# Attention phase of the hybrid layer: forget-gate bias strips loaded by DMA, new order of value columns, residual halves by accumulating DMA

A Trainium2 kernel in Tile, reviewed for correctness before it was run.

## The reference

~~~python
import math
import jax, jax.numpy as jnp
from jax import lax
import numpy as np
D_MODEL = 1024
BATCH = 1
SEQ = 512
DEPTH = 1
HEAD_DIM = 64
N_HEADS_FOX = 8
N_HEADS_DSA = 8
N_IDX_HEADS = 8
IDX_DIM = 64
TOPK_MAX = 256
Q_BLOCK = 128
N_BUCKETS = 32
MAX_DISTANCE = 128
D_FF = 2816
EPS = 1e-6
NEG_INF = -1e30
FOX_W = N_HEADS_FOX * HEAD_DIM
DSA_W = N_HEADS_DSA * HEAD_DIM
IDX_Q_W = N_IDX_HEADS * IDX_DIM
IN_SPLITS = (FOX_W, FOX_W, FOX_W, N_HEADS_FOX,
             DSA_W, HEAD_DIM, HEAD_DIM,
             IDX_Q_W, IDX_DIM, N_IDX_HEADS,
             D_MODEL, D_MODEL)
IN_WIDTH = 3 * FOX_W + N_HEADS_FOX + DSA_W + 2 * HEAD_DIM + IDX_Q_W + IDX_DIM + N_IDX_HEADS + 2 * D_MODEL
kernel_name = "hybrid_fox_dsa_macaron_gated"
def rms_norm(x, g):
    xf = x.astype(jnp.float32)
    y = xf * lax.rsqrt(jnp.mean(xf * xf, axis=-1, keepdims=True) + EPS)
    return (y * g.astype(jnp.float32)).astype(x.dtype)
def swiglu_ffn(x, g, w_gate, w_up, w_down):
    h = rms_norm(x, g)
    return (jax.nn.silu(h @ w_gate) * (h @ w_up)) @ w_down
def t5_causal_bucket(rel):
    max_exact = N_BUCKETS // 2
    relf = jnp.maximum(rel, 1).astype(jnp.float32)
    large = max_exact + (jnp.log(relf / max_exact) / math.log(MAX_DISTANCE / max_exact)
                         * (N_BUCKETS - max_exact)).astype(jnp.int32)
    large = jnp.minimum(large, N_BUCKETS - 1)
    return jnp.where(rel < max_exact, rel, large)
def split_columns(z):
    outs, off = [], 0
    for w in IN_SPLITS:
        outs.append(z[..., off:off + w])
        off += w
    return outs
def fox_attention(q, k, v, log_f):
    S = q.shape[1]
    cum = jnp.cumsum(log_f, axis=1).transpose(0, 2, 1)
    scale = HEAD_DIM ** -0.5
    outs = []
    for start in range(0, S, Q_BLOCK):
        end = start + Q_BLOCK
        logits = jnp.einsum('bqhd,bkhd->bhqk', q[:, start:end], k[:, :end]).astype(jnp.float32) * scale
        logits = logits + cum[:, :, start:end, None] - cum[:, :, None, :end]
        qpos = jnp.arange(start, end)[:, None]
        kpos = jnp.arange(end)[None, :]
        logits = jnp.where(kpos <= qpos, logits, NEG_INF)
        p = jax.nn.softmax(logits, axis=-1).astype(v.dtype)
        outs.append(jnp.einsum('bhqk,bkhd->bqhd', p, v[:, :end]))
    return jnp.concatenate(outs, axis=1)
def dsa_attention(q, k, v, q_idx, k_idx, w_idx, rel_bias):
    S = q.shape[1]
    topk = min(TOPK_MAX, S // 4)
    scale = HEAD_DIM ** -0.5
    idx_scale = IDX_DIM ** -0.5
    w = w_idx.astype(jnp.float32) * (N_IDX_HEADS ** -0.5)
    gather = jax.vmap(lambda arr, ind: arr[ind])
    outs = []
    for start in range(0, S, Q_BLOCK):
        end = start + Q_BLOCK
        n_keys = min(S, max(end, topk))
        qpos = jnp.arange(start, end)
        kpos = jnp.arange(n_keys)
        causal = kpos[None, :] <= qpos[:, None]
        s_idx = jax.nn.relu(jnp.einsum('bqhd,bkd->bqhk', q_idx[:, start:end],
                                       k_idx[:, :n_keys]).astype(jnp.float32) * idx_scale)
        score = jnp.einsum('bqhk,bqh->bqk', s_idx, w[:, start:end])
        score = jnp.where(causal[None], score, NEG_INF)
        _, sel = lax.top_k(score, topk)
        valid = sel <= qpos[None, :, None]
        k_sel = gather(k, sel)
        v_sel = gather(v, sel)
        logits = jnp.einsum('bqhd,bqkd->bhqk', q[:, start:end], k_sel).astype(jnp.float32) * scale
        bucket = t5_causal_bucket(jnp.maximum(qpos[None, :, None] - sel, 0))
        bias = rel_bias.astype(jnp.float32)[bucket]
        logits = logits + bias.transpose(0, 3, 1, 2)
        logits = jnp.where(valid[:, None], logits, NEG_INF)
        p = jax.nn.softmax(logits, axis=-1).astype(v.dtype)
        outs.append(jnp.einsum('bhqk,bqkd->bqhd', p, v_sel))
    return jnp.concatenate(outs, axis=1)
def setup_inputs(seed: int = 0) -> dict:
    key = jax.random.key(seed)
    ks = jax.random.split(key, 24)
    f32 = jnp.float32
    def dense(k, fan_in, fan_out):
        return jax.random.normal(k, (fan_in, fan_out), f32) * fan_in ** -0.5
    def gain(k, n):
        return 1.0 + 0.02 * jax.random.normal(k, (n,), f32)
    return {
        "x": jax.random.normal(ks[0], (BATCH, SEQ, D_MODEL), f32),
        "ffn1_norm": gain(ks[1], D_MODEL),
        "ffn1_w_gate": dense(ks[2], D_MODEL, D_FF),
        "ffn1_w_up": dense(ks[3], D_MODEL, D_FF),
        "ffn1_w_down": dense(ks[4], D_FF, D_MODEL),
        "mix_norm": gain(ks[5], D_MODEL),
        "w_in": dense(ks[6], D_MODEL, IN_WIDTH),
        "b_forget": 1.0 + 0.1 * jax.random.normal(ks[7], (N_HEADS_FOX,), f32),
        "fox_q_norm": gain(ks[8], HEAD_DIM),
        "fox_k_norm": gain(ks[9], HEAD_DIM),
        "dsa_q_norm": gain(ks[10], HEAD_DIM),
        "dsa_k_norm": gain(ks[11], HEAD_DIM),
        "rel_bias": 0.5 * jax.random.normal(ks[12], (N_BUCKETS, N_HEADS_DSA), f32),
        "w_branch_a": dense(ks[13], FOX_W, D_MODEL),
        "w_branch_b": dense(ks[14], DSA_W, D_MODEL),
        "w_out": dense(ks[15], D_MODEL, D_MODEL),
        "ffn2_norm": gain(ks[16], D_MODEL),
        "ffn2_w_gate": dense(ks[17], D_MODEL, D_FF),
        "ffn2_w_up": dense(ks[18], D_MODEL, D_FF),
        "ffn2_w_down": dense(ks[19], D_FF, D_MODEL),
    }
def reference(x, ffn1_norm, ffn1_w_gate, ffn1_w_up, ffn1_w_down, mix_norm, w_in, b_forget,
              fox_q_norm, fox_k_norm, dsa_q_norm, dsa_k_norm, rel_bias,
              w_branch_a, w_branch_b, w_out, ffn2_norm, ffn2_w_gate, ffn2_w_up, ffn2_w_down):
    B, S, _ = x.shape
    for _layer in range(DEPTH):
        x = x + 0.5 * swiglu_ffn(x, ffn1_norm, ffn1_w_gate, ffn1_w_up, ffn1_w_down)
        h = rms_norm(x, mix_norm)
        (fq, fk, fv, ff, dq, dk, dv, iq, ik, iw, ga, gb) = split_columns(h @ w_in)
        fq = rms_norm(fq.reshape(B, S, N_HEADS_FOX, HEAD_DIM), fox_q_norm)
        fk = rms_norm(fk.reshape(B, S, N_HEADS_FOX, HEAD_DIM), fox_k_norm)
        fv = fv.reshape(B, S, N_HEADS_FOX, HEAD_DIM)
        log_f = jax.nn.log_sigmoid((ff + b_forget).astype(jnp.float32))
        o_a = fox_attention(fq, fk, fv, log_f).reshape(B, S, FOX_W)
        dq = rms_norm(dq.reshape(B, S, N_HEADS_DSA, HEAD_DIM), dsa_q_norm)
        dk = rms_norm(dk, dsa_k_norm)
        iq = iq.reshape(B, S, N_IDX_HEADS, IDX_DIM)
        o_b = dsa_attention(dq, dk, dv, iq, ik, iw, rel_bias).reshape(B, S, DSA_W)
        merged = jax.nn.sigmoid(ga) * (o_a @ w_branch_a) + jax.nn.sigmoid(gb) * (o_b @ w_branch_b)
        x = x + merged @ w_out
        x = x + 0.5 * swiglu_ffn(x, ffn2_norm, ffn2_w_gate, ffn2_w_up, ffn2_w_down)
    return x
_drawn_inputs = setup_inputs
def setup_inputs(seed=0):
    import zlib
    import numpy as np
    out = dict(_drawn_inputs(seed))
    spreads = {}
    factors = {'ffn1_norm': 4.753,
     'mix_norm': 4.041,
     'b_forget': 4.808,
     'fox_q_norm': 8.0,
     'fox_k_norm': 8.0,
     'dsa_q_norm': 8.0,
     'dsa_k_norm': 8.0,
     'ffn2_norm': 7.522,
     'rel_bias': 3.072}
    for name, (base, spread) in spreads.items():
        noise = np.random.default_rng([zlib.crc32(name.encode()), seed]).standard_normal(out[name].shape)
        drawn = base * np.exp(spread * noise) if base else spread * noise
        out[name] = __import__('jax').numpy.asarray(drawn.astype(out[name].dtype))
    for name, factor in factors.items():
        out[name] = (out[name] * factor).astype(out[name].dtype)
    return out
~~~

## The kernel before

This version passed the check below.

Parts that the change does not touch are left out, as marked.

~~~python
from contextlib import ExitStack, nullcontext
from collections import deque
from itertools import chain, cycle
import numpy as np
import concourse.bass as bass
import concourse.tile as tile
from concourse import mybir
from concourse.masks import make_identity
from concourse._compat import with_exitstack
F32 = mybir.dt.float32
F32R = mybir.dt.float32r
AF = mybir.ActivationFunctionType
OP = mybir.AluOpType
AX = mybir.AxisListType
PSUM = bass.MemoryType.PSUM
P = 128
T = 512
NT = T // P
D = 1024
KD = D // P
DFF = 2816
KF = DFF // P
FILL = (2.1, 2.3, 2.0, 2.0, 1.7, 1.7, 1.7, 1.7, 2.0, 2.0, 1.9, 1.9, 1.9, 1.9, 2.0, 2.2)
FILL_LAST = 0.8
FILL_IX = 0.5
TOPK_PRE, TOPK_BEAT = 1.1, 0.25
ADDING = range(6, 16)
MM = 0.64
WARM = 10
H = 8
DH = 64
TOPK = 128
EPS = 1e-6
BIG = 1e30
S_W = 208
GA = ("g_ffn1", "g_mix", "g_ffn2")
GROUPS = ((0, 4), (4, 10), (10, 16), (16, 22))
PLAIN = 4
HT = T // 2
HK = KD // 2
GK = 3
HALVED = (4, 10, 16)
FIRST = [0, 1, 4, 5, 2, 3, 6, 7]
@with_exitstack
def tile_hybrid_layer(ctx: ExitStack, tc: tile.TileContext, a: dict):
    nc = tc.nc
    V, S, G, PE = nc.vector, nc.scalar, nc.gpsimd, nc.tensor
    ctx.enter_context(tc.manual_schedule(engines={mybir.EngineType.PE}))
    const = ctx.enter_context(tc.tile_pool(name="const", bufs=1))
    xpool = ctx.enter_context(tc.tile_pool(name="xpool", bufs=1))
    wpool = ctx.enter_context(tc.tile_pool(name="wpool", bufs=3))
    tmp = ctx.enter_context(tc.tile_pool(name="tmp", bufs=6))
    small = ctx.enter_context(tc.tile_pool(name="small", bufs=4))
    psum = ctx.enter_context(tc.tile_pool(name="psum", bufs=1, space=PSUM))
    def acc_tile(name):
        return psum.tile([P, T], F32, tag="acc", bufs=3, name=name)
    def tmp_tile(name):
        return tmp.tile([P, T], F32, tag="t", name=name)
    ones = const.tile([P, P], F32, name="ones")
    G.memset(ones, 1.0)
    idle = psum.tile([P, T], F32, tag="pt", bufs=2, name="idle")
    for _ in range(WARM):
        PE.matmul(idle[:, 0:P], ones, ones, start=True, stop=True)
    ident = const.tile([P, P], F32, name="ident")
    make_identity(nc, ident)
    trin = const.tile([P, P], F32, name="trin")
    G.memset(trin, 1.0)
    G.affine_select(out=trin, in_=trin, compare_op=OP.is_ge, fill=0.0, base=0,
                    pattern=[[1, P]], channel_multiplier=-1)
    cpos = const.tile([P, P], F32, name="cpos")
    G.memset(cpos, 0.0)
    G.affine_select(out=cpos, in_=cpos, compare_op=OP.is_ge, fill=BIG, base=0,
                    pattern=[[-1, P]], channel_multiplier=1)
    nhalf = const.tile([P, 8], F32, name="nhalf")
    G.memset(nhalf, -0.5)
    gx = const.tile([P, 3 * KD + KD * T], F32, name="gx")
# ... lines 77 to 79 left out
    hg = const.tile([P, 4], F32, name="hg")
    bf = const.tile([P, H], F32, name="bf")
    const.tile([P, 40], F32, name="pad")
    xh, xl = [None] * KD, [None] * KD
    def stream(i, dtype, name):
        return xpool.tile([P, 2 * T], dtype, tag=f"X{i}", name=name)
# ... lines 86 to 89 left out
    def raw_tile(tag):
        return wpool.tile([P, 1024], F32, tag=tag, bufs=1, name=tag)
    places = cycle((19, 16))
    def split_w(raw, f=1024, adding=False, halves=False, between=None):
        at = next(places) if halves else 0
        wh = wpool.tile([P, 1088], F32R, tag="wh", name="wh")[:, at:]
        wl = wpool.tile([P, 1088], F32R, tag="wl", name="wl")[:, at:]
# ... lines 97 to 99 left out
        if adding:
            S.mul(wl[:, :f], wh[:, :f].bitcast(F32), -1.0)
            G.dma_start(wl[:, :f], raw[:, :f], accum_op=OP.add)
        else:
            V.tensor_sub(wl[:, :f], raw[:, :f], wh[:, :f].bitcast(F32))
        return wh[:, :1024], wl[:, :1024]
    def load_w(src, n, m, raw=None, adding=False):
# ... lines 107 to 109 left out
        wh = wpool.tile([P, 1088], F32R, tag="wh", name="wh")
        wl = wpool.tile([P, 1088], F32R, tag="wl", name="wl")
        at = 48 if m > P else 0
        wh, wl = (w[:, at:at + f] for w in (wh, wl))
        with tc.high_priority(offset=1 if first else 30):
            nc.sync.dma_start(raw[:, :f].rearrange("p (n m) -> p n m", n=n), src)
            S.copy(wh, raw[:, :f])
            if adding:
                S.mul(wl, wh.bitcast(F32), -1.0)
                G.dma_start(wl, raw[:, :f], accum_op=OP.add)
            else:
                V.tensor_sub(wl, raw[:, :f], wh.bitcast(F32))
# ... lines 122 to 136 left out
    def square(d, pool=None):
        sq = (tmp.tile([P, T], F32, tag="ssq", bufs=1, name="ssq") if d == 0 else
              pool.tile([P, T], F32, name=f"sq{d}") if pool else tmp_tile("sq"))
# ... lines 140 to 147 left out
    def norm_stats():
        ps = psum.tile([P, T], F32, tag="pt", bufs=2, name="ps_ssq")
        for t in range(NT):
            PE.matmul(ps[:, t:t + 1], ssq[0][:, t * P:(t + 1) * P], ones[:, 0:1], start=True, stop=True)
        v = small.tile([P, NT], F32, tag="v", name="v")
        V.tensor_scalar(v, ps[:, 0:NT], 1.0 / D, EPS, op0=OP.mult, op1=OP.add)
        r = small.tile([P, NT], F32, tag="rstd", bufs=2, name="rstd")
        G.tensor_tensor(r, v, nhalf[:, 0:NT], op=OP.pow)
        yield r
        pb = psum.tile([P, T], F32, tag="pt", bufs=2, name="ps_rb")
        for t in range(NT):
            PE.transpose(pb[:, t * P:(t + 1) * P], r[:, t:t + 1].to_broadcast([P, P]), ident)
        rb = tmp.tile([P, T], F32, tag="rb", bufs=1, name="rb")
# ... lines 161 to 169 left out
    def ffn(n, nxt):
# ... lines 171 to 173 left out
        with tc.tile_pool(name=f"ffn{n}", bufs=1) as ap, tc.tile_pool(name=f"halves{n}", bufs=1) as hp:
            act = {}
            def act_tiles(f):
                q, lo = f // 2, next(lo for lo, hi in GROUPS if lo <= f < hi)
                j = q - lo // 2
                if q not in act:
                    act[q] = [ap.tile([P, 2 * T], F32R, tag=f"a{j}{i}", name=f"a{i}") for i in "hl"]
# ... lines 181 to 189 left out
            def halves(q):
                lo = next(lo for lo, hi in GROUPS if lo <= 2 * q < hi)
                j = q - lo // 2
                if q not in act:
                    tiles = [ap.tile([P, 2 * T], F32R, tag=f"a{j}{i}", name=f"a{i}") for i in "hl"]
                    ta = stream(6 + j, F32R, "ta") if j < 2 else ap.tile([P, 2 * T], F32R, tag="a2t", name="ta")
                    b1 = ap.tile([P, T], F32R, tag=f"a{j}b", name="b1")
# ... lines 197 to 204 left out
            def high(q, nm, src, cols):
                S.copy(halves(q)[nm][0][:, cols], src[:, cols])
            def low(q, nm, src, cols):
                h, l = (t[:, cols] for t in halves(q)[nm])
                V.tensor_sub(l, src[:, cols], h.bitcast(F32))
# ... lines 210 to 255 left out
            def parts_tile(nm, cols):
                return [hp.tile([P, HK * cols], F32R, tag=nm + i, name=nm + i)
# ... lines 258 to 267 left out
            def combine(k):
                xn = ap.tile([P, 2 * T], F32, tag="rd", name="xn")
# ... lines 270 to 312 left out
            def run_up(f):
                def run(w):
                    pu = fm_product(w, "pu", {}, psum.tile([P, T], F32, tag="s", bufs=2, name="pu1") if f == 1 else None)
# ... lines 316 to 320 left out
            def bank(tag, name):
                return psum.tile([P, T], F32, tag=tag, bufs=3 if tag == "acc" else 2, name=name)
# ... lines 323 to 394 left out
            def halved_steps(lo, s):
# ... lines 396 to 400 left out
                def split(src, between=None):
                    return split_w(src, n_w, halves=True, between=between)
                def add(dst, x0, x1):
                    return lambda: V.tensor_add(dst[:, :n_w], x0[:, :n_w], x1[:, :n_w])
                def split_a():
# ... lines 406 to 566 left out
            if first:
                banks += [acc_tile("pg"), acc_tile("pu")] + [
                    psum.tile([P, T], F32, tag="s", bufs=2, name=nm) for nm in ("pg1", "pu1")]
# ... lines 570 to 593 left out
            def load():
# ... lines 595 to 598 left out
                t = ap.tile([P, 1024], F32, tag=tag, name=tag) if tag in ("rd", "re", "rf") else raw_tile(tag)
# ... lines 600 to 613 left out
            for i, st in enumerate(steps):
# ... lines 615 to 628 left out
                while after:
                    after.popleft()()
                if rbs and combos:
                    for _ in range(2):
                        if next(combos, "end") == "end":
                            combos = None
                            free.add("rd")
                            used.append("rd")
                            break
            in_order.close()
# ... lines 639 to 642 left out
    with tc.tile_pool(name="begin", bufs=1) as bp, tc.manual_schedule(
            engines={mybir.EngineType.SP, mybir.EngineType.Activation, mybir.EngineType.DVE}):
        squares = []
        def load_first(lo, hi):
            raw = bp.tile([P, (hi - lo) * P], F32, name=f"raw{lo}")
            nc.sync.dma_start(raw, a["w_first"][:, lo * P:hi * P])
            return [raw, lo, hi]
        def split_first(raw, lo, hi, cuts=()):
            wh, wl = (wpool.tile([P, 1088], F32R, tag=nm, name=nm) for nm in ("wh", "wl"))
# ... lines 652 to 657 left out
        def load_x(d):
            nc.sync.dma_start(x[d], a["x"][:, 3 * KD + d * T:3 * KD + (d + 1) * T])
        S.dma_start(gx[:, :3 * KD + T], a["x"][:, :3 * KD + T])
        loads = [load_first(0, 2), load_first(2, 8)]
        for d in range(1, KD):
            load_x(d)
            if d in (2, 4, 6):
                loads.append(load_first(4 * d, 4 * d + 8))
        split_first(*loads[0])
        for d in range(KD):
# ... lines 668 to 672 left out
            if d > 3:
                squares.append(square(d - 4, bp))
            if d == 0:
                split_first(*loads[1], cuts=(4,))
# ... lines 677 to 679 left out
        for nm in ("w_gate1", "w_up1"):
            tag = next(raw_tags)
            raws.append((raw_tile(tag), tag))
            nc.sync.dma_start(raws[-1][0].rearrange("p (n m) -> p n m", n=KD), a[nm][0])
        def split_raw(raw, tag):
            ready.append(([t.rearrange("p (n m) -> p n m", n=KD) for t in split_w(raw)], tag))
        squares += [square(d, bp) for d in range(4, KD)]
        for d in range(3, KD):
            add_square(d, squares[d])
        for raw in raws:
            split_raw(*raw)
    nc.sync.dma_start(hg, a["hgain"])
    nc.sync.dma_start(bf, a["bforget"])
    gq = const.tile([P, 2], F32, name="gq")
    V.tensor_scalar(gq, hg[:, 0:2], -0.125, None, op0=OP.mult)
    part = {}
    def to_mix(d, by_dma):
# ... lines 697 to 700 left out
        if d in (1, 5):
            def add():
                G.dma_start(part[d - 1], sq, accum_op=OP.add)
            return [add]
        if d in (0, 2, 4):
            part[d] = sq
        else:
            sums.append(lambda: V.tensor_add(part[2], part[2], sq))
    sums = []
    tags = ffn(1, to_mix)
    for add in sums:
        add()
    for d in (2, 4):
        V.tensor_add(ssq[0], ssq[0], part[d])
    raw_tags = cycle(tags)
    with (tc.tile_pool(name="mix", bufs=1) as mp, ExitStack() as att_ctx,
          tc.tile_pool(name="mix_dram", bufs=1, space=bass.MemoryType.DRAM) as mp_dram):
        at = att_ctx.enter_context(tc.tile_pool(name="att", bufs=1))
        norm = norm_stats()
        rt = rb = None
        tn, fv, iq, pA, ga, gb = {}, {}, [], [], [], []
        kept = mp_dram.tile([P, 5, T], F32, name="kept")
        sg = at.tile([P, NT, S_W - 128], F32, name="sg")
        sd = [at.tile([P, NT, 2, DH], F32, tag="cb", bufs=2, name="sd") for _ in range(2)]
        dkh = at.tile([P, T], F32R, name="dkh")
        dkl = at.tile([P, T], F32R, name="dkl")
        dvv = at.tile([P, NT, P], F32R, name="dvv")
        cum = at.tile([P, NT, H], F32, name="cum")
        ncum = at.tile([P, NT, H], F32, name="ncum")
        dram = att_ctx.enter_context(tc.tile_pool(name="dram", bufs=1, space=bass.MemoryType.DRAM))
        cum_rows = dram.tile([H, T], F32, name="cum_rows")
        wi = at.tile([P, NT, H], F32, name="wi")
        sc = [None] + [at.tile([P, P * (i + 1)], F32, name=f"sc{i}") for i in range(1, NT)]
        def evac_split(ps, g, hi, lo):
            S.mul(hi, ps, g)
            V.scalar_tensor_tensor(lo, ps, g, hi.bitcast(F32), op0=OP.mult, op1=OP.subtract)
        def qk_scale(src, nh):
            sq = tmp_tile("sqh")
            S.activation(sq[:, :nh * DH], src, AF.Square)
            ss = small.tile([P, 8], F32, tag="ss", name="ss")
            V.tensor_reduce(ss[:, :nh], sq[:, :nh * DH].rearrange("p (h d) -> p h d", d=DH), axis=AX.X, op=OP.add)
            V.tensor_scalar(ss[:, :nh], ss[:, :nh], 1.0 / DH, EPS, op0=OP.mult, op1=OP.add)
            r = small.tile([P, 8], F32, tag="rh", name="rh")
            G.tensor_tensor(r[:, :nh], ss[:, :nh], nhalf[:, :nh], op=OP.pow)
            return r
        def transposed(cols, name, acc=False):
            ps = acc_tile(name) if acc else psum.tile([P, T], F32, tag="pt", bufs=2, name=name)
            for t in range(NT):
                PE.transpose(ps[:, t * P:(t + 1) * P], cols(t), ident)
            return ps
        def stack_split(ps, g, nm):
            out = []
            for hf in range(2):
                own, oth = slice(hf * DH, hf * DH + DH), slice(DH - hf * DH, P - hf * DH)
                st = at.tile([P, T], F32R, tag=nm[hf], bufs=2, name="st")
                if g is None:
                    S.copy(st[own, P:], ps[own, P:])
                    V.tensor_sub(st[oth, P:], ps[own, P:], st[own, P:].bitcast(F32))
                else:
                    S.mul(st[own], ps[own], g[own])
                    V.scalar_tensor_tensor(st[oth], ps[own], g[own], st[own].bitcast(F32),
                                           op0=OP.mult, op1=OP.subtract)
                out.append(st)
            return out
        def stack_mm(out, st, k, i, n):
            b = slice(i * P, (i + 1) * P)
            PE.matmul(out[:, :n], st[:, b], k[0][:, :n], start=True, stop=False)
            PE.matmul(out[:, :n], st[:, b], k[1][:, :n], start=False, stop=True)
        def fm_proj(w, moving, kn, done, begin=0):
            def run():
# ... lines 771 to 781 left out
        def tm_proj(ws, cols, done, value_bank=False, order=range(KD)):
            def run():
                ps = [acc_tile("ps_t"), psum.tile([P, T], F32, tag="pv", name="ps_t") if value_bank else acc_tile("ps_t")]
                ps = [t[:, :2 * cols].rearrange("p (u c) -> p u c", u=2) for t in ps]
                for c in range(2):
                    wh, wl = ws[c]()
                    for t in range(NT):
                        for kk in range(4):
                            i, k = 4 * c + kk, order[4 * c + kk]
                            mm3(ps[t // 2][:, t % 2], xh[k][:, t * P:(t + 1) * P], xl[k][:, t * P:(t + 1) * P],
                                wh[:, kk], wl[:, kk], i == 0 and t % 2 == 0, i == KD - 1 and t % 2 == 1)
                            if i == KD - 1 and t % 2:
                                done(t // 2, ps[t // 2])
                            yield MM / 2
            return run
        chunks, banks = [], []
        def weight(src, n, m):
            me = len(chunks)
            chunks.append([src, n, m, None])
            def take():
                for i, c in enumerate(chunks[me:me + 3], me):
# ... lines 803 to 806 left out
        def small_done(b, ps):
            nonlocal rt
            banks.append(ps)
            if b == 0:
                return
            rt = next(norm)
            for t in range(NT):
                p = banks[t // 2][:, t % 2]
                S.mul(sd[1][:, t], p[:, None, DH:2 * DH].to_broadcast([P, 2, DH]), rt[:, t:t + 1])
                S.mul(sg[:, t], p[:, 128:S_W], rt[:, t:t + 1])
                S.mul(sd[0][:, t], p[:, None, 0:DH].to_broadcast([P, 2, DH]), rt[:, t:t + 1])
                V.tensor_scalar(wi[:, t], sg[:, t, 72:80], rt[:, t:t + 1], DH ** -0.5 * H ** -0.5,
                                op0=OP.mult, op1=OP.mult)
        def iq_done(ps):
            iq.extend(stack_split(ps, None, ("qh", "ql") if len(iq) < 4 else ("ph", "pl")))
        def normed(key):
            def done(b, ps):
                kn = mp.tile([P, T], F32, tag="tn", bufs=8, name="kn")
# ... lines 825 to 832 left out
        def values(hf):
            def done(b, ps):
                for t in (2 * b, 2 * b + 1):
                    vt = mp.tile([P, 4, P], F32R, tag=f"r{2 * t + hf}", name="fv")
# ... lines 837 to 846 left out
        def keep_branch(ps):
            d = len(pA)
            t = mp.tile([P, T], F32, tag=f"r{d}", name="pA")
# ... lines 850 to 854 left out
        def keep_gate(ps):
            g = mp.tile([P, T], F32, tag="tn", bufs=8, name="ga")
# ... lines 857 to 864 left out
        def keep_gate_b(ps):
            d = len(gb)
            g = (tmp_tile("gs") if d == 6 else
                 mp.tile([P, T], F32, tag=("kh", "kh", "kl", "kl", "oh0", "ol0")[d], bufs=3 if d < 4 else 1, name="gb"))
# ... lines 869 to 874 left out
        oA = ([mp.tile([P, T], F32R, tag=f"oh{c}", name="oAh") for c in range(4)],
              [mp.tile([P, T], F32R, tag=f"ol{c}", name="oAl") for c in range(4)])
        units, upto = [], {}
        def unit(name, run):
            units.append(run)
            upto[name] = len(units)
        def gate(d, done):
            unit(f"ga{d}", fm_proj(weight(a["w_ga"][d], KD, P), (xh, xl), KD, done))
        unit("s", tm_proj([weight(a["w_s"][:, 4 * c:4 * c + 4], 4, S_W) for c in range(2)], S_W, small_done,
                          order=FIRST))
        for c in range(4):
# ... lines 886 to 891 left out
        gate(3, spill_gate)
        unit("fv0", tm256("w_fv", 0, values(0), True))
        unit("fk1", tm256("w_fk", 1, normed("fk1")))
        unit("fq1", tm256("w_fq", 1, normed("fq1")))
# ... lines 896 to 904 left out
        class Products:
            def __init__(self):
                self.at, self.gen, self.debt = 0, None, 0.0
            def step(self):
                while self.at < len(units):
                    if self.gen is None:
# ... lines 911 to 916 left out
            def run(self, us, upto=None):
                self.debt += us
                while self.debt > 0 and self.at < (len(units) if upto is None else upto):
                    d = self.step()
                    if d is None:
                        break
                    self.debt -= d
                self.debt = min(self.debt, 0.0)
            def finish(self, upto):
                while self.at < upto:
                    self.step()
        prod = Products()
        prod.finish(2)
        rb = next(norm)
        ikh = mp.tile([P, T], F32R, tag="kh", bufs=3, name="ikh")
        ikl = mp.tile([P, T], F32R, tag="kl", bufs=3, name="ikl")
# ... lines 933 to 936 left out
        def dsa_keys():
            for t in range(NT):
                r = qk_scale(sd[0][:, t, 0], 1)
                V.tensor_scalar(sd[0][:, t], sd[0][:, t], r[:, 0:1], None, op0=OP.mult)
                S.copy(dvv[:, t, 0:64], sg[:, t, 0:64])
                V.tensor_sub(dvv[:, t, 64:128], sg[:, t, 0:64], dvv[:, t, 0:64].bitcast(F32))
            yield
            evac_split(transposed(lambda t: sd[0][:, t].rearrange("p a d -> p (a d)"), "ps_dk"), hg[:, 3:4], dkh, dkl)
        def forget():
            z = small.tile([P, NT, H], F32, tag="z", bufs=1, name="z")
            V.tensor_add(z, sg[:, :, 64:72], bf[:, None, :].to_broadcast([P, NT, H]))
            na = small.tile([P, NT, H], F32, tag="na", bufs=1, name="na")
            V.scalar_tensor_tensor(na, z, -1.0, z, op0=OP.mult, op1=OP.min)
            e = small.tile([P, NT, H], F32, tag="e", bufs=1, name="e")
            S.activation(e, na, AF.Exp)
            u1 = small.tile([P, NT, H], F32, tag="u1", bufs=1, name="u1")
            V.tensor_scalar(u1, e, 1.0, None, op0=OP.add)
            ln = small.tile([P, NT, H], F32, tag="ln", bufs=1, name="ln")
            S.activation(ln, u1, AF.Ln)
            cr = small.tile([P, NT, H], F32, tag="cr", bufs=1, name="cr")
            V.tensor_scalar(cr, u1, 1.0, None, op0=OP.subtract)
            V.tensor_sub(cr, e, cr)
            V.reciprocal(u1, u1)
            V.tensor_mul(cr, cr, u1)
            V.tensor_add(ln, ln, cr)
            lf = small.tile([P, NT, H], F32, tag="lf", bufs=1, name="lf")
            V.scalar_tensor_tensor(lf, z, 0.0, ln, op0=OP.min, op1=OP.subtract)
            before = small.tile([P, NT, H], F32, tag="u1", bufs=1, name="before")
            G.memset(before[:, 0], 0.0)
            for t in range(1, NT):
                V.tensor_add(before[:, t], before[:, t - 1], lf[:, t - 1])
            yield
            pc = psum.tile([P, T], F32, tag="pt", bufs=2, name="pc")
            PE.matmul(pc[:, :NT * H], trin, lf.rearrange("p t h -> p (t h)"), start=True, stop=False)
            PE.matmul(pc[:, :NT * H], ones, before.rearrange("p t h -> p (t h)"), start=False, stop=True)
            V.tensor_copy(cum, pc[:, :NT * H].rearrange("p (t h) -> p t h", t=NT))
            V.tensor_scalar(ncum, cum, -1.0, None, op0=OP.mult)
            yield
            ps = psum.tile([P, T], F32, tag="pt", bufs=2, name="ps_ct")
            for t in range(NT):
                PE.transpose(ps[0:H, t * P:(t + 1) * P], cum[:, t], ident)
            cum_t = tmp_tile("cum_t")[0:H]
            S.copy(cum_t, ps[0:H])
            nc.sync.dma_start(cum_rows, cum_t)
        def topk_steps():
            for r in range(TOPK // 8):
                for i in range(1, NT):
                    m8 = small.tile([P, 8], F32, tag="m8", bufs=6, name="m8")
                    V.max(m8, sc[i])
                    yield
                    V.match_replace(out=sc[i], in_to_replace=m8, in_values=sc[i], imm_value=-3e38)
                    yield
            for i in range(1, NT):
                V.tensor_scalar(sc[i], sc[i], -2e38, BIG, op0=OP.is_gt, op1=OP.mult)
                yield
        topk = topk_steps()
# ... lines 993 to 995 left out
        def topk_run(n):
            nonlocal topk_debt
            topk_debt += n
            with tc.issue_after(anchor[0].ins) if anchor[0] else nullcontext():
                while topk_debt >= 1:
                    next(topk, 0)
                    topk_debt -= 1
        for h in range(H):
# ... lines 1004 to 1006 left out
            for i in range(1, NT):
                n = P * (i + 1)
                prod.run(FILL_IX)
                ps = psum.tile([P, T], F32, tag="s" if (h * 3 + i) % 2 else "pt", bufs=2, name="ps_ix")
# ... lines 1011 to 1013 left out
                if h == 0:
                    V.tensor_scalar(sc[i], r[:, :n], wi[:, i, 0:1], None, op0=OP.mult)
                else:
                    V.scalar_tensor_tensor(sc[i], r[:, :n], wi[:, i, h:h + 1], sc[i], op0=OP.mult, op1=OP.add)
                if h == H - 1:
                    V.tensor_sub(sc[i][:, n - P:n], sc[i][:, n - P:n], cpos)
        later = [dsa_keys(), forget()]
        for g in later:
            next(g)
        def softmax_block(g, i, q, k, bias, pr, st):
            n = P * (i + 1)
            b = bias(i)
            ps = psum.tile([P, T], F32, tag="s", bufs=2, name="ps_qk")
            stack_mm(ps, q[g % 2], k[g % 2], i, n)
            p = at.tile([P, n], F32, tag=f"p{i}", bufs=2, name="p")
            mn, rs = st[0][:, i:i + 1], st[1][:, i:i + 1]
            anchor[0] = V.tensor_tensor_reduce(out=p, in0=ps[:, :n], in1=b, scale=1.0, scalar=3e38,
                                               op0=OP.add, op1=OP.min, accum_out=mn)
            S.activation(p, p, AF.Exp, bias=mn, scale=-1.0, accum_out=rs)
            V.reciprocal(rs, rs)
            G.tensor_scalar(p, p, rs, 1.0, op0=OP.mult, op1=OP.mult)
            pr[i] = p
        def flip(j, pr):
            pt = psum.tile([P, T], F32, tag="pt", bufs=2, name="pt")
            for i in range(j, NT):
                PE.transpose(pt[:, i * P:(i + 1) * P], pr[i][:, j * P:(j + 1) * P], ident)
            ph = at.tile([P, T], F32R, tag="ph", bufs=2, name="ph")
            pl = at.tile([P, T], F32R, tag="pl", bufs=2, name="pl")
            sl = slice(j * P, T)
            S.copy(ph[:, sl], pt[:, sl])
            V.tensor_sub(pl[:, sl], pt[:, sl], ph[:, sl].bitcast(F32))
            return ph, pl
        def weigh(po, j, vv, ph, pl):
            sl = slice(j * P, T)
            PE.matmul(po[:, sl], vv, ph[:, sl], start=(j == 0), stop=False)
            def low():
                PE.matmul(po[:, sl], vv, pl[:, sl], start=False, stop=(j == NT - 1))
            if j == NT - 1:
                low()
            else:
                put_off.append(low)
        def head_out(gg, po, o2):
            h = gg % H
            own, oth = slice((h % 2) * 64, (h % 2) * 64 + 64), slice(64 - (h % 2) * 64, 128 - (h % 2) * 64)
            o = tmp_tile("o")
            S.copy(o[own], po[oth])
            if gg < 6:
                o3 = tmp_tile("o3")
                S.copy(o3[own], po[own])
                G.tensor_add(o[own], o3[own], o[own])
            else:
                V.tensor_add(o[own], po[own], o[own])
            last_out[0] = S.copy(o2[0][h // 2][own], o[own])
            (V if gg < H else G).tensor_sub(o2[1][h // 2][own], o[own], o2[0][h // 2][own].bitcast(F32))
        def columns(tiles, c, name, acc):
            return transposed(lambda t: tiles[t // 2][:, t % 2, c * P:(c + 1) * P], name, acc)
        def get_q(g):
            nm, c = ("fq", g // 2) if g < H else ("dq", g // 2 - 4)
            prod.finish(upto[f"{nm}{c // 2}"])
            gain = gq[:, 0:1] if g < H else gq[:, 1:2]
            return stack_split(columns(tn[f"{nm}{c // 2}"], c % 2, "ps_q", g >= H), gain, ("qh", "ql"))
        def get_k(g):
# ... lines 1076 to 1082 left out
            for hf in range(2):
                own, oth = slice(hf * DH, hf * DH + DH), slice(DH - hf * DH, P - hf * DH)
                hi, lo = k = [mp.tile([P, T], F32R, tag=tag, bufs=3, name=tag) for tag in ("kh", "kl")]
                evac_split(ps[own], gain[own], hi[own], lo[own])
                for t in k:
                    nc.sync.dma_start(t[oth].bitcast(F32), t[own].bitcast(F32))
                out.append(k)
            return out
        def get_bias(g):
            cb = at.tile([P, T], F32, tag="cb", bufs=2, name="cb")
            nc.sync.dma_start(cb, cum_rows[g:g + 1, :].to_broadcast([P, T]) if g < H else a["rel"][g - H])
            def bias(i):
                n = P * (i + 1)
                b = tmp_tile("b")
                if g < H:
                    G.tensor_scalar(b[:, :n], cb[:, :n], 1.0, ncum[:, i, g:g + 1], op0=OP.mult, op1=OP.add)
                    G.affine_select(out=b[:, i * P:n], in_=b[:, i * P:n], compare_op=OP.is_ge, fill=BIG, base=0,
                                    pattern=[[-1, P]], channel_multiplier=1)
                else:
                    G.tensor_sub(b[:, :n], sc[i] if i else cpos, cb[:, T - n:T])
                return b[:, :n]
            return bias
        while prod.at < upto["fq0"]:
            prod.run(MM)
            topk_run(TOPK_PRE)
        for g in later:
            next(g, 0)
        for step in range(30):
            prod.run(MM, upto["fv0"])
            topk_run(TOPK_PRE)
            if step == 5:
                nk = get_k(0)
            if step == 10:
                next(later[1], 0)
            if step == 15:
                nq = get_q(0)
            if step == 24:
                nb = get_bias(0)
        prod.finish(upto["fv0"])
        probs = {}
        flipped = None
        po = None
        oB = [], []
        put_off = []
        def value_step(g, j):
            nonlocal flipped, po
            new = (g, j, *flip(j, probs[g])) if g < 2 * H else None
            if flipped:
                fg, fj, ph, pl = flipped
                if fj == 0:
                    po = acc_tile("po") if fg > H and fg % 2 else psum.tile([P, T], F32, tag="pv", name="po")
                if fg < H:
                    if fj == 0 and fg == 4:
                        prod.finish(upto["fv1"])
                    weigh(po, fj, fv[fj, fg // 4][:, fg % 4], ph, pl)
                else:
                    weigh(po, fj, dvv[:, fj], ph, pl)
                if fj == NT - 1:
                    if fg in (H, H + 2):
                        if fg > H:
                            prod.finish(upto["ba7"])
                        for part, nm in zip(oB, ("oh", "ol")):
                            part += [mp.tile([P, T], F32R, tag=f"{nm}{c}", name="oB") for c in range(1, 4)] if fg > H else [
                                mp.tile([P, T], F32R, tag="k" + nm[1], bufs=3, name="oB")]
                    head_out(fg, po, oA if fg < H else oB)
            flipped = new
        def limit(g, s):
            return upto["dq1"] if g < 6 else upto["ga7"] if 4 * g + s < 4 * 9 + 2 else len(units)
        for g in range(2 * H):
            q, k, bias = nq, nk, nb
            probs[g] = [None] * NT
            st = [small.tile([P, NT], F32, tag=nm, name=nm) for nm in ("mn", "rs")]
            for s in range(NT):
                vg, vj = (g - 1, s - 1) if s else (g - 2, NT - 1)
                if vg >= 0:
                    value_step(vg, vj)
                topk_run(TOPK_BEAT)
                softmax_block(g, NT - 1 - s, q, k, bias, probs[g], st)
                prod.run(FILL[g] / 2, limit(g, s))
                while put_off:
                    put_off.pop()()
                if g + 1 < 2 * H:
                    if s == 0:
                        nb = get_bias(g + 1)
                    if s == 0 and g % 2:
                        nk = get_k(g + 1)
                    if s == 1 and g % 2:
                        nq = get_q(g + 1)
                prod.run(FILL[g] / 2, limit(g, s))
                topk_run(TOPK_BEAT)
                if g == H - 1 and s == NT - 1:
                    for _ in topk:
                        pass
                if g == 2 * H - 2:
                    ga[s] = mp.tile([P, T], F32, tag="tn", bufs=8, name="ga")
                    nc.sync.dma_start(ga[s], kept[:, s])
        for d in range(4):
            G.tensor_mul(ga[d], ga[d], rb)
            half_tanh(ga[d])
            gated(pA[d], pA[d], ga[d])
        for g, j in ((14, 3), (15, 0), (15, 1), (15, 2), (15, 3), (16, 0)):
            value_step(g, j)
            prod.run(FILL_LAST)
            while put_off:
                put_off.pop()()
        prod.finish(len(units))
        att_ctx.close()
        with tc.tile_pool(name="late", bufs=1) as lp:
            mh, ml = [], []
            gb[6] = lp.tile([P, T], F32, name="gb6")
            nc.sync.dma_start(gb[6], kept[:, 4])
            ps = fm_product(load_w(a["w_gb"][7], KD, P), "ps_gb")
            gb.append(lp.tile([P, T], F32, name="gb7"))
            V.tensor_mul(gb[7], ps, rb)
            for d in range(KD):
# ... lines 1198 to 1205 left out
                mh.append(lp.tile([P, T], F32R, name=f"mh{d}"))
                ml.append(lp.tile([P, T], F32R, name=f"ml{d}"))
                S.mul(mh[d], m, 0.5)
                V.scalar_tensor_tensor(ml[d], m, 0.5, mh[d].bitcast(F32), op0=OP.mult, op1=OP.subtract)
            for d in range(KD):
                wh, wl = load_w(a["w_out"][d], KD, P)
# ... lines 1212 to 1216 left out
                add_square(d)
    ffn(2, lambda d, cols: nc.sync.dma_start(a["y"][:, d, cols], x[d][:, cols]))
def _fm(w):
    k, n = w.shape
# ... lines 1221 to 1224 left out
def _tm256(w):
    k, n = w.shape
    return w.reshape(k // P, P, n // 256, 256).transpose(2, 1, 0, 3)
def _bucket(rel):
    rel = np.asarray(rel)
    me = 16
    relf = np.maximum(rel, 1).astype(np.float32)
    large = me + (np.log(relf / np.float32(me)) / np.float32(np.log(8.0)) * np.float32(16)).astype(np.int32)
    return np.where(rel < me, rel, np.minimum(large, 31))
def _layout(x, ffn1_norm, ffn1_w_gate, ffn1_w_up, ffn1_w_down, mix_norm, w_in, b_forget,
            fox_q_norm, fox_k_norm, dsa_q_norm, dsa_k_norm, rel_bias,
# ... lines 1236 to 1262 left out
    dist = np.maximum(384 + np.arange(P)[:, None] - np.arange(T)[None, :], 0)
    o["rel"] = rel_bias[_bucket(dist)].transpose(2, 0, 1)
    return {k: np.ascontiguousarray(v) for k, v in o.items()}
def kernel(**inputs):
# ... lines 1267 to 1272 left out
    for name, arr in lay.items():
        arrays[f"in_{name}_dram"] = arr
        aps[name] = nc.dram_tensor(f"in_{name}_dram", arr.shape, mybir.dt.from_np(arr.dtype), kind="ExternalInput").ap()
    aps["y"] = nc.dram_tensor("out_0_dram", (P, KD, T), F32, kind="ExternalOutput").ap()
    with tile.TileContext(nc, schedule_with_timeline_sim=True) as tc:
        tile_hybrid_layer(tc, aps)
    r = run_bass_kernel_spmd(nc, [arrays], core_ids=[0])
# ... lines 1280 to 1282 left out
~~~

## The change

The change takes work off GpSimd and VectorE in the attention loop. Softmax ignores a constant per query row, so the forget-gate bias becomes the cumulative row alone: it is broadcast from DRAM into per-block strips and masked in place on the diagonal block, one head ahead, in slots that `sd` and `sg` leave free. Value columns are weighed in the order `COLUMNS = (2, 1, 0, 3)`, with the first one opening the PSUM bank. The low halves of most head outputs are formed by a ScalarE negate and an accumulating DMA, and the top-k steps are spread more densely.

~~~diff
--- before.py
+++ after.py
@@ -22,9 +22,10 @@
 KF = DFF // P
 FILL = (2.1, 2.3, 2.0, 2.0, 1.7, 1.7, 1.7, 1.7, 2.0, 2.0, 1.9, 1.9, 1.9, 1.9, 2.0, 2.2)
 FILL_LAST = 0.8
 FILL_IX = 0.5
-TOPK_PRE, TOPK_BEAT = 1.1, 0.25
+COLUMNS = (2, 1, 0, 3)
+TOPK_PRE, TOPK_BEAT = 1.1, 0.35
 ADDING = range(6, 16)
 MM = 0.64
 WARM = 10
 H = 8
@@ -719,15 +720,13 @@
         norm = norm_stats()
         rt = rb = None
         tn, fv, iq, pA, ga, gb = {}, {}, [], [], [], []
         kept = mp_dram.tile([P, 5, T], F32, name="kept")
-        sg = at.tile([P, NT, S_W - 128], F32, name="sg")
+        sg = at.tile([P, 3 * P], F32, tag="sg", name="sg")[:, :NT * (S_W - 128)].rearrange("p (t c) -> p t c", t=NT)
         sd = [at.tile([P, NT, 2, DH], F32, tag="cb", bufs=2, name="sd") for _ in range(2)]
         dkh = at.tile([P, T], F32R, name="dkh")
         dkl = at.tile([P, T], F32R, name="dkl")
         dvv = at.tile([P, NT, P], F32R, name="dvv")
-        cum = at.tile([P, NT, H], F32, name="cum")
-        ncum = at.tile([P, NT, H], F32, name="ncum")
         dram = att_ctx.enter_context(tc.tile_pool(name="dram", bufs=1, space=bass.MemoryType.DRAM))
         cum_rows = dram.tile([H, T], F32, name="cum_rows")
         wi = at.tile([P, NT, H], F32, name="wi")
         sc = [None] + [at.tile([P, P * (i + 1)], F32, name=f"sc{i}") for i in range(1, NT)]
@@ -968,16 +967,18 @@
             yield
             pc = psum.tile([P, T], F32, tag="pt", bufs=2, name="pc")
             PE.matmul(pc[:, :NT * H], trin, lf.rearrange("p t h -> p (t h)"), start=True, stop=False)
             PE.matmul(pc[:, :NT * H], ones, before.rearrange("p t h -> p (t h)"), start=False, stop=True)
+            cum = small.tile([P, NT, H], F32, tag="cr", bufs=1, name="cum")
             V.tensor_copy(cum, pc[:, :NT * H].rearrange("p (t h) -> p t h", t=NT))
-            V.tensor_scalar(ncum, cum, -1.0, None, op0=OP.mult)
             yield
             ps = psum.tile([P, T], F32, tag="pt", bufs=2, name="ps_ct")
             for t in range(NT):
                 PE.transpose(ps[0:H, t * P:(t + 1) * P], cum[:, t], ident)
             cum_t = tmp_tile("cum_t")[0:H]
             S.copy(cum_t, ps[0:H])
+            e = small.tile([P, NT, H], F32, tag="e", bufs=1, name="e")
+            S.activation(e[0:H, 0, 0:1], cum_t[:, 0:1], AF.Exp)
             nc.sync.dma_start(cum_rows, cum_t)
         def topk_steps():
             for r in range(TOPK // 8):
                 for i in range(1, NT):
@@ -1028,11 +1029,11 @@
             p = at.tile([P, n], F32, tag=f"p{i}", bufs=2, name="p")
             mn, rs = st[0][:, i:i + 1], st[1][:, i:i + 1]
             anchor[0] = V.tensor_tensor_reduce(out=p, in0=ps[:, :n], in1=b, scale=1.0, scalar=3e38,
                                                op0=OP.add, op1=OP.min, accum_out=mn)
-            S.activation(p, p, AF.Exp, bias=mn, scale=-1.0, accum_out=rs)
+            exps.append(S.activation(p, p, AF.Exp, bias=mn, scale=-1.0, accum_out=rs))
             V.reciprocal(rs, rs)
-            G.tensor_scalar(p, p, rs, 1.0, op0=OP.mult, op1=OP.mult)
+            scaled.append(G.tensor_scalar(p, p, rs, 1.0, op0=OP.mult, op1=OP.mult))
             pr[i] = p
         def flip(j, pr):
             pt = psum.tile([P, T], F32, tag="pt", bufs=2, name="pt")
             for i in range(j, NT):
@@ -1044,11 +1045,11 @@
             V.tensor_sub(pl[:, sl], pt[:, sl], ph[:, sl].bitcast(F32))
             return ph, pl
         def weigh(po, j, vv, ph, pl):
             sl = slice(j * P, T)
-            PE.matmul(po[:, sl], vv, ph[:, sl], start=(j == 0), stop=False)
+            PE.matmul(po[:, sl], vv, ph[:, sl], start=(j == COLUMNS[0]), stop=False, skip_group_check=True)
             def low():
-                PE.matmul(po[:, sl], vv, pl[:, sl], start=False, stop=(j == NT - 1))
+                PE.matmul(po[:, sl], vv, pl[:, sl], start=False, stop=(j == NT - 1), skip_group_check=True)
             if j == NT - 1:
                 low()
             else:
                 put_off.append(low)
@@ -1063,9 +1064,14 @@
                 G.tensor_add(o[own], o3[own], o[own])
             else:
                 V.tensor_add(o[own], po[own], o[own])
             last_out[0] = S.copy(o2[0][h // 2][own], o[own])
-            (V if gg < H else G).tensor_sub(o2[1][h // 2][own], o[own], o2[0][h // 2][own].bitcast(F32))
+            low = o2[1][h // 2][own]
+            if gg % H < H - 2:
+                S.mul(low, o2[0][h // 2][own].bitcast(F32), -1.0)
+                G.dma_start(low, o[own], accum_op=OP.add)
+            else:
+                V.tensor_sub(low, o[own], o2[0][h // 2][own].bitcast(F32))
         def columns(tiles, c, name, acc):
             return transposed(lambda t: tiles[t // 2][:, t % 2, c * P:(c + 1) * P], name, acc)
         def get_q(g):
             nm, c = ("fq", g // 2) if g < H else ("dq", g // 2 - 4)
@@ -1087,20 +1093,34 @@
                 for t in k:
                     nc.sync.dma_start(t[oth].bitcast(F32), t[own].bitcast(F32))
                 out.append(k)
             return out
+        def causal_rows(g, i):
+            if i:
+                strip = at.tile([P, T] if i > 1 else [P, 3 * P], F32, tag="cb" if i > 1 else "sg",
+                                bufs=2 if i > 1 else 1, name="cb")
+            else:
+                strip = strips[1][:, 2 * P:]
+            n = P * (i + 1)
+            with tc.issue_after(exps[-1].ins) if exps else nullcontext():
+                (S if exps else G).dma_start(strip[:, :n], cum_rows[g:g + 1, :n].to_broadcast([P, n]))
+            strips[i] = strip
+        def causal(i):
+            n, strip = P * (i + 1), strips[i]
+            with tc.issue_after(scaled[-1].ins) if scaled else nullcontext():
+                G.affine_select(out=strip[:, i * P:n], in_=strip[:, i * P:n], compare_op=OP.is_ge, fill=BIG, base=0,
+                                pattern=[[-1, P]], channel_multiplier=1)
+        strips = {}
+        exps, scaled = [], []
+        def forget_bias(i):
+            return strips[i][:, :P * (i + 1)]
         def get_bias(g):
             cb = at.tile([P, T], F32, tag="cb", bufs=2, name="cb")
-            nc.sync.dma_start(cb, cum_rows[g:g + 1, :].to_broadcast([P, T]) if g < H else a["rel"][g - H])
+            nc.sync.dma_start(cb, a["rel"][g - H])
             def bias(i):
                 n = P * (i + 1)
                 b = tmp_tile("b")
-                if g < H:
-                    G.tensor_scalar(b[:, :n], cb[:, :n], 1.0, ncum[:, i, g:g + 1], op0=OP.mult, op1=OP.add)
-                    G.affine_select(out=b[:, i * P:n], in_=b[:, i * P:n], compare_op=OP.is_ge, fill=BIG, base=0,
-                                    pattern=[[-1, P]], channel_multiplier=1)
-                else:
-                    G.tensor_sub(b[:, :n], sc[i] if i else cpos, cb[:, T - n:T])
+                G.tensor_sub(b[:, :n], sc[i] if i else cpos, cb[:, T - n:T])
                 return b[:, :n]
             return bias
         while prod.at < upto["fq0"]:
             prod.run(MM)
@@ -1116,9 +1136,13 @@
                 next(later[1], 0)
             if step == 15:
                 nq = get_q(0)
             if step == 24:
-                nb = get_bias(0)
+                for i in (3, 2, 1, 0):
+                    causal_rows(0, i)
+            if step == 29:
+                for i in (3, 2, 1, 0):
+                    causal(i)
         prod.finish(upto["fv0"])
         probs = {}
         flipped = None
         po = None
@@ -1128,12 +1152,12 @@
             nonlocal flipped, po
             new = (g, j, *flip(j, probs[g])) if g < 2 * H else None
             if flipped:
                 fg, fj, ph, pl = flipped
-                if fj == 0:
+                if fj == COLUMNS[0]:
                     po = acc_tile("po") if fg > H and fg % 2 else psum.tile([P, T], F32, tag="pv", name="po")
                 if fg < H:
-                    if fj == 0 and fg == 4:
+                    if fj == COLUMNS[0] and fg == 4:
                         prod.finish(upto["fv1"])
                     weigh(po, fj, fv[fj, fg // 4][:, fg % 4], ph, pl)
                 else:
                     weigh(po, fj, dvv[:, fj], ph, pl)
@@ -1148,23 +1172,31 @@
             flipped = new
         def limit(g, s):
             return upto["dq1"] if g < 6 else upto["ga7"] if 4 * g + s < 4 * 9 + 2 else len(units)
         for g in range(2 * H):
-            q, k, bias = nq, nk, nb
+            q, k, bias = nq, nk, forget_bias if g < H else nb
             probs[g] = [None] * NT
             st = [small.tile([P, NT], F32, tag=nm, name=nm) for nm in ("mn", "rs")]
             for s in range(NT):
-                vg, vj = (g - 1, s - 1) if s else (g - 2, NT - 1)
+                vg, vj = (g - 1, COLUMNS[s - 1]) if s else (g - 2, NT - 1)
                 if vg >= 0:
                     value_step(vg, vj)
                 topk_run(TOPK_BEAT)
                 softmax_block(g, NT - 1 - s, q, k, bias, probs[g], st)
                 prod.run(FILL[g] / 2, limit(g, s))
                 while put_off:
                     put_off.pop()()
                 if g + 1 < 2 * H:
-                    if s == 0:
+                    if g + 1 < H:
+                        for i in ((3,), (2,), (), (1, 0))[s]:
+                            causal_rows(g + 1, i)
+                    elif s == 0:
                         nb = get_bias(g + 1)
+                    if 0 < g < H and s == 1:
+                        causal(1)
+                        causal(0)
+                    if g + 1 < H and s > 1:
+                        causal(5 - s)
                     if s == 0 and g % 2:
                         nk = get_k(g + 1)
                     if s == 1 and g % 2:
                         nq = get_q(g + 1)
@@ -1179,9 +1211,9 @@
         for d in range(4):
             G.tensor_mul(ga[d], ga[d], rb)
             half_tanh(ga[d])
             gated(pA[d], pA[d], ga[d])
-        for g, j in ((14, 3), (15, 0), (15, 1), (15, 2), (15, 3), (16, 0)):
+        for g, j in ((14, 3), *((15, j) for j in COLUMNS), (16, 0)):
             value_step(g, j)
             prod.run(FILL_LAST)
             while put_off:
                 put_off.pop()()
~~~

## The check

The check is the build for the chip, then a run in the instruction-level simulator with its race detector on. The run must end, and the outputs must be finite and agree with the reference within bounds. The ways it can end:

A. it passes
B. a data race: two accesses to the same memory (SBUF, PSUM or DRAM) that nothing orders, a PSUM bank conflict among them
C. a semaphore race: a wait that different increments can meet, or an increment or clear that is not ordered with a wait and can change what the wait sees
D. deadlock or hang: instructions wait on each other for ever, whether the build finds the cycle, the simulator stops, or the run times out
E. NaN or inf turns up in an output or on the way
F. wrong values: finite, but they differ from the reference by more than the check allows
G. a read of memory that was never written or still holds another tile's data, or an access out of bounds
H. the build refuses the kernel: no space, an operand or instruction that the hardware rules do not allow, or a check of the builder such as low-precision accumulation
I. the chip stops the program with an error

## The review, before the run

**PSUM accumulation in `weigh` (least trusted).** The first column is now j=2, so `start=True` covers only `po[:, 256:512]`. Column 1 then writes 128:512 and column 0 writes 0:512, both with `start=False`, and column 3 ends on 384:512. This is right only if the start clears the written-bits of the whole bank. The Trainium skill's "PSUM — Partial Sum Buffer" says it does: the clear covers the 2 KiB bank over the written quadrants, and a later matmul overwrites where the bit is clear.

`po` is exactly one bank on 128 partitions. Columns 128:256 are therefore overwritten at j=1 and columns 0:128 at j=0, and everything else adds. The deferred `low()` of a column runs after that column's high matmul and before the next column, because `put_off` is drained every beat and PE keeps program order. `tm_proj` in the passing version already depends on this rule: its start flag is `i == 0 and t % 2 == 0`, while the odd half of the bank never gets a start. `skip_group_check=True` covers the group check.

**Column bookkeeping.** Head g-1 gets columns 2, 1, 0 at s=1..3, and column 3 at s=0 of head g+1. `po` is allocated at `fj == COLUMNS[0]`, and `head_out` runs at `fj == NT - 1`, which is still last. The tail list is (14,3), (15,2), (15,1), (15,0), (15,3), (16,0). `fv1` is finished before the first column of head 4. `flip` reads blocks i≥j of a head whose four blocks are complete. `p3` of head g reuses the slot of head g-2 after `flip(g-2, 3)`.

**Strips in "cb" (2 slots).** The first writes go strip3(0), strip2(0), strip3(1), strip2(1) and so on. `causal_rows(g+1, 3)` comes after block 3 of head g has read its strip, and `causal_rows(g+1, 2)` comes after block 2. Each reused slot has only earlier accessors. Both `sd` tiles have their last visible read before step 24. `get_bias(8)` takes the slot of strip3(7), and `get_bias(9)` takes that of strip2(7).

**Strips in "sg" (1 slot).** The tile has 384 columns: strip 1 uses 0:256 and strip 0 uses 256:384. The tile for head g+1 is first written at s=3, after block 0 of head g. The original `sg` is last read in the first parts of `dsa_keys` and `forget`.

**Masking.** Head 0 is masked at step 29. For later heads, strips 3 and 2 are masked at s=2 and s=3 of the preceding head, and strips 1 and 0 at s=1 of their own head. Every strip is masked once before use. Column 384 onward of a strip-2 tile is unwritten but never read.

**Ordering and deadlock.** `cum_rows` is written at step 10 and first read at step 24, and it is a tracked DRAM tile. The `issue_after` edges point from later ACT or Pool instructions to earlier ones. With PE in program order and slots reused forward, no cycle appears.

**Accumulating DMA in `head_out`.** `S.mul(low, …, -1.0)` and then `G.dma_start(low, o[own], accum_op=OP.add)` has the form of the existing `wl` split, including the F32R destination on the GpSimd queue. Source and destination use the same partitions. Tile sees the write of `low`, the DMA's access and the PE read.

**`forget` and space.** `cum` in tag "cr" follows the last read of `cr`, and the second `e` follows the last read of the first. Its exp reads a log-sigmoid, which is at most 0, so it stays finite. In `at`, 320+32+32 floats become 384, so the size does not change.

**Numerics.** Dropping `ncum` shifts p and `mn` equally. With these gains the cumulative sums are probably a few hundred and the logits around 64, so the added rounding is about 1e-5, as in the reference's own float32 sum. Masked entries stay near 1e30 and give exp 0. The top-k selection depends on neither. A higher `TOPK_BEAT` only moves steps; the generator is drained at g=7, s=3.

Chances: A 0.89, B 0.02, C 0.01, D 0.02, E 0.01, F 0.02, G 0.01, H 0.02, I 0.00.

Forecast: A

## The result

The version passed the check. It also gave the right result on a Trainium2 chip.

## Which parts matter

Each of these was run through the same check:

- the change without its part at lines 728 to 980 (from `cum = at.tile([P, NT, H], F32, name="cum")`) of the kernel before: was refused by the build ("ValueError: Not enough space for pool "att" with 42.375 kb per partition, max_allocated=0 in MemoryType.SB. There was 42.21875 kb per partition left /   Pool allocated at kernel.py:719 /   line 1310, in kernel: tile_hybrid_layer(tc, aps)")
- the change without its part at lines 1032 to 1067 (from `S.activation(p, p, AF.Exp, bias=mn, scale=-1.0, accum_out=rs)`) of the kernel before: read memory that it had not written, or went out of bounds ("RuntimeError: Attempt to read data for psum tensor po_5688 (id: 142) accessed memory that's potentially conflicting with /   - ps_t_5219 (line 783, id: 126)")

## Why

**Opening of the `po` bank.** Columns now arrive as 2, 1, 0, 3, and `weigh` opens the bank with `start=(j == COLUMNS[0])`. The opener writes only `po[:, 256:512]`. The Trainium skill's "PSUM — Partial Sum Buffer" states that such a matmul clears the written-bits of the whole 2 KiB bank over the quadrants it writes. Column 1 therefore overwrites 128:256, column 0 overwrites 0:128, and all else adds.

The second run with a part left out decides this place. That part holds the start flag, so the opener fell back to `start=(j == 0)` while the column order stayed new. Column 2 then came first with no start, on a bank whose bits an earlier tile had set. The build line named for `ps_t` is the allocation in `tm_proj`, whose value bank has tag "pv", as `po` has for `fg < H`. The simulator stopped on "Attempt to read data for psum tensor po_5688 (id: 142) accessed memory that's potentially conflicting with" `ps_t_5219`.

The bookkeeping moved with the flag: `po` is taken at `fj == COLUMNS[0]`, `fv1` is finished there, and column 3 stays last, so `stop` and `head_out` at `NT - 1` still hold.

**Room in `att`.** `sg` grows from 320 to 384 floats, 256 bytes per partition, so that strip 1 (256 columns) and strip 0 (128) fit in one tile. `cum` and `ncum` gave up 128 bytes each. The first run kept the larger `sg` and put both back: it needed 42.375 kb against 42.21875 kb, 160 bytes too many. By the same count the version that passed needs 42.125 kb, with 96 bytes to spare. Keeping only one of the two tiles would be 32 bytes over (not run).

**Strips reused one head ahead.** Tag "cb" has two slots, first written in the order 3, 2, 3, 2. `causal_rows(g + 1, i)` runs with `((3,), (2,), (), (1, 0))[s]`, each time after `softmax_block` has read the strip being replaced: block 3 at s=0, block 2 at s=1, blocks 1 and 0 by s=3. `strips[i] = strip` also changes the dictionary, so a reload of strip 3, 2 or 0 one beat earlier would give that block of head g the row of head g+1: finite wrong values (not run).

**Mask once.** `causal(5 - s)` masks strips 3 and 2 of head g+1 at s=2 and s=3. `causal(1)` and `causal(0)` run at s=1 of their own head. Head 0 is masked at step 29, which is why that call carries `0 < g`. A mask left out would let future keys into the softmax (not run).

**Dropped row term.** `ncum` was constant along a query row, so `p` and the minimum `mn` shift together and `exp(mn - p)` is unchanged apart from rounding.

**Accumulating DMA.** `S.mul(low, ...)`, then `G.dma_start(low, o[own], accum_op=OP.add)`, then the PE read all touch the same tile, so Tile orders them. The form is that of the weight split in the version before.

**Not settled.** The second run left out the appends to `exps` and `scaled`, the start flag with `skip_group_check=True`, and the new `head_out` together and stopped at `po`. It says nothing of the `issue_after` edges or of the accumulating DMA alone. No run isolates `skip_group_check=True`, the second `e`, or the margin of the numerics.

## On a chip

The printed result says that this version also gave the right result on a Trainium2 chip, so little stays open for these inputs. A simulator pass alone would leave open whether silicon clears the whole bank for the half-width opener, and the skill page named above reports that as measured on trn2. The accumulating DMA reads `low` and writes it later with nothing holding the bytes in between, so "DMA: Bandwidth & Descriptors" asks for a wait on the earlier DMA's semaphore; Tile generates such waits, and the check passed with its race detector on.

## The review in hindsight

The forecast was right. The step that decided it was to take the start flag as the least trusted place and follow the columns: "`start=True` covers only `po[:, 256:512]`", then overwrite where the bit is clear, then add. The run with that part left out failed at exactly this tile.

The review also counted the pool: "320+32+32 floats become 384, so the size does not change." The other run bears this out, since putting `cum` and `ncum` back beside the larger `sg` was refused. The review did not ask how much room was left, which its visible lines could not tell.

One step is thin. "The `issue_after` edges point from later ACT or Pool instructions to earlier ones" does not check that each block traces an instruction on the engine of its anchor. The code shows that it does: `causal_rows` issues on `S` behind an ACT exp, and `causal` runs on `G` behind a Pool scale.

## What to carry to other kernels

When the order of an accumulation changes, move the start flag, the tile's allocation and the closing step with it, and check that the opener's clear reaches every column that later matmuls write. On trn2 the clear covers the opener's one bank and the quadrants it writes, and it also clears the bits of any other group open there, so check the bank, the quadrants and the neighbours; a first matmul without a start adds onto what the last tile left wherever the bits are still set. When a tile grows to serve a second use, count its bytes against those the same change frees, because a few dozen floats can decide whether the pool fits.
